# A change to a kernel

A Trainium2 kernel in raw Bass. Each change is traced through the code before it is run; then its result is given, and at the end why.

## The inputs

From the reference program:

~~~python
D_MODEL = 1024
BATCH = 1
SEQ = 256
DEPTH = 1
DEC_BATCH = 8
DEC_SEQ = 1
PAST_LEN = 2048
PAGE_SIZE = 128
N_BRANCH = 4
BR_WIDTH = D_MODEL // 2
N_GROUPS = 4
GROUP_CH = BR_WIDTH // N_GROUPS
CHUNK = 128
CONV_B_WIDTH = 3
POOL_WINDOWS = (2, 4, 8, 16)
POOL_STATE = max(POOL_WINDOWS) - 1
CONF_WIDTH = 31
N_EXPERTS = 64
TOP_K = 8
N_EXPERT_GROUPS = 8
TOPK_GROUPS = 4
D_EXPERT = D_MODEL // 4
D_SHARED = D_EXPERT
ROUTED_SCALE = 2.5
EPS = 1e-6
A_COLS = 2 * BR_WIDTH
B_COLS = 3 * BR_WIDTH
C_COLS = BR_WIDTH
D_COLS = 2 * BR_WIDTH
G_COLS = N_BRANCH * D_MODEL
IN_COLS = A_COLS + B_COLS + C_COLS + D_COLS + G_COLS
IN_SPLITS = (A_COLS, A_COLS + B_COLS, A_COLS + B_COLS + C_COLS, A_COLS + B_COLS + C_COLS + D_COLS)
kernel_name = "hybrid_gated_conv_pool_chunkmlp_moe_decoder_step"
~~~

The reference program's inputs, by name, type and shape:

~~~text
x_prompt: float32 [1, 256, 1024]
x_sample: float32 [8, 1, 1024]
state_conv: float32 [1, 8, 2, 512]
state_pool: float32 [1, 8, 15, 512]
state_conf: float32 [1, 8, 30, 512]
c_prompt: float32 [1, 1024]
c_sample: float32 [8, 1024]
ada_w: float32 [1, 1024, 6144]
ada_b: float32 [1, 6144]
norm1_g: float32 [1, 1024]
norm2_g: float32 [1, 1024]
w_in: float32 [1, 1024, 8192]
sgu_ln_g: float32 [1, 512]
sgu_ln_b: float32 [1, 512]
sgu_w: float32 [1, 4, 128, 128]
sgu_b: float32 [1, 4, 128]
conv_w: float32 [1, 3, 512]
pool_w: float32 [1, 4, 128, 128]
pool_scale: float32 [1, 512]
conf_w: float32 [1, 31, 512]
conf_b: float32 [1, 512]
conf_ln_g: float32 [1, 512]
conf_ln_b: float32 [1, 512]
w_branch: float32 [1, 4, 512, 1024]
w_out: float32 [1, 1024, 1024]
router_w: float32 [1, 1024, 64]
router_bias: float32 [1, 64]
e_gate: float32 [1, 64, 1024, 256]
e_up: float32 [1, 64, 1024, 256]
e_down: float32 [1, 64, 256, 1024]
s_gate: float32 [1, 1024, 256]
s_up: float32 [1, 1024, 256]
s_down: float32 [1, 256, 1024]
final_g: float32 [1024]
~~~

## The kernel

This version passes the check below. Parts that the changes do not touch are left out, as marked.

~~~python
from contextlib import ExitStack
import numpy as np
import concourse.bass as bass
from concourse import mybir
F32 = mybir.dt.float32
I32 = mybir.dt.int32
ALU = mybir.AluOpType
ACT = mybir.ActivationFunctionType
AX = mybir.AxisListType
P = 128
D = 1024
KT = D // P
BR = D // 2
CT = BR // P
SEQ = 256
NS = 8
TOK = SEQ + NS
TILES = [(0, P), (P, P), (2 * P, NS)]
NC_ROWS = NS + 1
HC, HP, HF = 2, 15, 30
NE = 64
NG = 8
TOPG = 4
FE = D // 4
EPS = 1e-6
ROUTED_SCALE = 2.5
BLK = 512
RING = 3
NBANK = 8
R_CONFW, R_CONVW, R_CONFB, R_CLNG, R_CLNB, R_PSC, R_N1G = 0, 31, 34, 35, 36, 37, 38
NPROW = 40
BLOCKS = ([("ada", j) for j in range(4)]
# ... lines 33 to 36 left out
SLOT = {b: i for i, b in enumerate(BLOCKS)}
BR_ORDER = (2, 1, 0, 3)
# ... lines 39 to 76 left out
JOBS = jobs_of_mixer()
JOB = {name: i for i, name in enumerate(JOBS)}
def bank_of(name):
    return JOB[name] % NBANK, JOB[name] // NBANK
LAST_JOB = {}
# ... lines 82 to 94 left out
BIG = 4096.0
CAP = P
ROUNDS = -(-TOK // CAP)
UNROLL = 4
NPARAM = 8
SLOTF = 2 * KT * FE + 2 * D
def bass_decoder_step(nc, x_prompt, x_sample, state_conv, state_pool, state_conf, c_prompt, c_sample,
# ... lines 102 to 107 left out
    with ExitStack() as ctx:
        def sb(name, shape, dt=F32):
            return ctx.enter_context(nc.sbuf_tensor(name, shape, dt))
        def sem(name):
            return ctx.enter_context(nc.semaphore(name))
        psum = ctx.enter_context(nc.psum_tensor("psum", [P, NBANK, 512], F32))
# ... lines 114 to 117 left out
        def take(n):
            at = used[0]
            used[0] += n
            assert used[0] <= 2 * SLOTF
            return early[:, at:at + n]
# ... lines 123 to 132 left out
        xn = sb("xn", [P, 3, D])
        hT = sb("hT", [P, KT, TOK])
        mod = sb("mod", [NC_ROWS, 4 * D])
        bc = sb("bc", [P, 4, D])
# ... lines 137 to 173 left out
        tok8 = sb("tok8", [P, 3])
        epsc = sb("epsc", [P, 1])
        gm = sb("gm", [P, 3, NG, 8])
        gs = sb("gs", [P, 3, NG])
        cmp_ = sb("cmp_", [P, 3, NG, NG])
        trig = sb("trig", [P, NG, NG])
        tokid = sb("tokid", [P, 3])
        valid = sb("valid", [P, 3])
        cnt_f = sb("cnt_f", [P, 1])
        cnt_i = sb("cnt_i", [P, 1], I32)
        lst = sb("lst", [P, 4])
        idx = sb("idx", [P, UNROLL, 3], I32)
        gcol = sb("gcol", [P, UNROLL, 1])
        hist = mT[:, :, :].rearrange("p k t -> p (k t)")[:, 0:4 * BR].rearrange("p (n c) -> p n c", n=4)
        hTf = hT[:, :, :].rearrange("p k t -> p (k t)")
        prow = hTf[0:NPROW, 0:BR]
        wsr = hTf[:, BR:2 * BR].rearrange("p (g q) -> p g q", g=CT)
        st_rows = bc[:, 3, :].rearrange("p (a c) -> p a c", a=2)
        st_conf, st_conv, st_pool = st_rows[:, 0, :], st_rows[:, 1, :], bc[:, 1, 0:BR]
        y_rows = mT[:, :, :].rearrange("p k t -> p (k t)")[:, 0:2 * D].rearrange("p (b d) -> p b d", b=2)
        xg = xn[:, 0:2, :]
        xnf = xn[:, :, :].rearrange("p t d -> p (t d)")
        sums = xnf[:, 0:544].rearrange("p (a n) -> p a n", a=2)
        prod = xnf[:, 544:784].rearrange("p (s h) -> p s h", s=NS)
        stat = xnf[:, 784:784 + 2 * TOK].rearrange("p (a t) -> p a t", a=2)
        silu = hTf[:, 0:512].rearrange("p (b f) -> p b f", b=2)
        act = hTf[:, 512:1024].rearrange("p (b f) -> p b f", b=2)
        actT = hTf[:, 1024:1536].rearrange("p (b j c) -> p b j c", b=2, j=2)
        mTf = mT[:, :, :].rearrange("p k t -> p (k t)")
        sh_act = mTf[:, 0:256]
        sh_actT = mTf[:, 256:512].rearrange("p (j c) -> p j c", j=2)
        sh_silu = mTf[:, 512:768]
        fing = bc[:, 0, :]
        oh = bc[:, 1, 0:6 * P].rearrange("p (b t c) -> p b t c", b=2, t=3)
        bank_full = [sem(f"bank_full{b}") for b in range(NBANK)]
        bank_free = [sem(f"bank_free{b}") for b in range(NBANK)]
        ring_full = [sem(f"ring_full{s}") for s in range(RING)]
        names = """cnt_ready ld_mod2 mrg_ready sh_load dn_done x_xt x_w moe_done fin_ready
                   out_done pool_chain consts ld_stage wg_masked states_done v_ready st_stored h2_ready
                   h2_stored x2_ready ld_fin lst_ready xt_done dma_may_go ys_act ys_dve x_idx
                   x_gat x_y x_sc c_silu x_norm h_ready ws_ready ld_param pooled_ready
                   g2_rows dconv_ready sq_ready ya_ready sel_ready oh_ready list_done xgt_act xgt_dve
                   act_ready gu_done actT_ready tact_done x_oh x_list x_xgt x_gu x_act
                   x_tact x_actT x_dn act_chain ld_c ld_x x_sq v_mean v_std
                   dn_ready yd_ready x2_sq sh_silu_ready silu_ready x_silu fin_red fin_sq dve_chain
                   ld_mod sg_used""".split()
        S = {n: sem(n) for n in names}
        fin_ld = [sem(f"fin_ld{t}") for t in range(3)]
        gathered = [sem(f"gathered{b}") for b in range(2)]
        scattered = [sem(f"scattered{b}") for b in range(2)]
        gu_full = [sem(f"gu_full{s}") for s in range(UNROLL)]
        down_full = [sem(f"down_full{s}") for s in range(UNROLL)]
        def col(c, r, n=P):
            return prm[0:n, c, r:r + 1]
        def await_full(eng, name):
            b, before = bank_of(name)
            eng.wait_ge(bank_full[b], before + 1)
            return psum[:, b, :]
        def free(ins, name):
            return ins.then_inc(bank_free[bank_of(name)[0]], 1)
        def await_freed(eng, name):
            b, before = bank_of(name)
            eng.wait_ge(bank_free[b], before + 1)
        def need(eng, sem_, value):
            if not isinstance(value, int) or value > 0:
                eng.wait_ge(sem_, value)
        def block_source(kind, j):
            if kind == "ada":
                return ada_w[0, :, j * BLK:(j + 1) * BLK].rearrange("(k p) n -> p k n", p=P)
            if kind == "win":
                return w_in[0, :, j * BLK:(j + 1) * BLK].rearrange("(k p) n -> p k n", p=P)
            if kind == "br":
                return w_branch[0, j].rearrange("(k p) n -> p k n", p=P)
            return w_out[0, :, j * BLK:(j + 1) * BLK].rearrange("(k p) n -> p k n", p=P)
        def ring_view(kind, j):
            k = CT if kind == "br" else KT
            return ring[:, SLOT[kind, j] % RING, :].rearrange("p (k n) -> p k n", k=k)
# ... lines 251 to 257 left out
        def extra_passes(eng, step):
            eng.wait_ge(S["cnt_ready"], 1)
            longest = eng.value_load(cnt_i[0:1, 0:1], min_val=0, max_val=TOK)
            with eng.If(longest > CAP):
                for r in range(1, ROUNDS):
                    with eng.Fori(0, NE) as e:
                        step(r, e, NE * (r - 1) + e)
        block = ctx.enter_context(nc.Block())
        @block.sync
        def _(sp):
# ... lines 268 to 278 left out
            def load_expert(e, s):
                sp.dma_start(wexp[:, s, 0:2048], gate_v[e]).then_inc(gu_full[s], 16)
                sp.dma_start(wexp[:, s, 2048:4096], up_v[e]).then_inc(gu_full[s], 16)
                sp.dma_start(wexp[:, s, 4096:6144], down_v[e]).then_inc(down_full[s], 16)
# ... lines 283 to 288 left out
            with sp.Fori(1, NE // UNROLL) as i:
                for s in range(UNROLL):
                    sp.wait_ge(S["dn_done"], UNROLL * i + (s - 3))
                    for w, base, f, n in ((e_gate, 0, gu_full[s], 2048), (e_up, 2048, gu_full[s], 2048),
                                          (e_down, 4096, down_full[s], 2048)):
                        view = {0: gate_v, 2048: up_v, 4096: down_v}[base]
                        sp.dma_start(wexp[:, s, base:base + n], view[bass.ds(UNROLL * i + s, 1)].rearrange("e p n -> (e p) n")).then_inc(f, 16)
            def extra(r, e, n):
                sp.wait_ge(S["x_xt"], n + 1)
                for at, view in ((0, gate_v), (2048, up_v), (4096, down_v)):
                    sp.dma_start(wexp[:, 0, at:at + 2048], view[bass.ds(e, 1)].rearrange("e p n -> (e p) n")).then_inc(S["x_w"], 16)
            sp.wait_ge(S["dn_done"], NE)
            extra_passes(sp, extra)
# ... lines 302 to 306 left out
                dst = y_sample[:, 0, :] if t == 2 else y_prompt[0, t0:t0 + n, :]
                sp.dma_start(dst, x_sb[0:n, t, :]).then_inc(S["out_done"], 16)
            sp.wait_ge(S["out_done"], 3 * 16)
        @block.gpsimd
        def _(pool):
            n_chain = [0]
            def link(ins):
                n_chain[0] += 1
                ins.then_inc(S["pool_chain"], 1)
                pool.wait_ge(S["pool_chain"], n_chain[0])
            g = nc.gpsimd
            g.memset(ident[:], 0.0)
            g.memset(sel8[:], 0.0)
            g.memset(ones[:], 1.0)
            g.memset(cmean[:], 1.0 / BR)
            g.memset(lower[:], 1.0)
            g.memset(trig[:], 1.0)
            link(g.memset(valid[:], 1.0))
            g.affine_select(out=ident[:], in_=ident[:], compare_op=ALU.not_equal, fill=1.0, base=0,
                            pattern=[[-1, P]], channel_multiplier=1).then_inc(S["consts"], 1)
            g.affine_select(out=sel8[:], in_=sel8[:], compare_op=ALU.not_equal, fill=1.0, base=-NS,
                            pattern=[[0, P]], channel_multiplier=1)
            g.affine_select(out=lower[:], in_=lower[:], compare_op=ALU.is_ge, fill=0.0, base=-1,
                            pattern=[[1, P]], channel_multiplier=-1)
            g.affine_select(out=trig[:], in_=trig[:], compare_op=ALU.is_ge, fill=0.0, base=-1,
# ... lines 332 to 342 left out
            g.memset(sc[:], 0.0).then_inc(S["consts"], 1)
            pool.wait_ge(S["ld_stage"], 12 * 16)
            g.affine_select(out=wsr, in_=wsr, compare_op=ALU.is_ge, fill=0.0, base=0,
                            pattern=[[0, CT], [-1, P]], channel_multiplier=1).then_inc(S["wg_masked"], 1)
            with nc.allow_non_contiguous_dma(reason="history rows"):
                g.dma_start(conv_s[0, :, 0:HC - 1, :], state_conv[0, :, 1:HC, :]).then_inc(S["states_done"], 16)
                g.dma_start(pool_s[0, :, 0:HP - 1, :], state_pool[0, :, 1:HP, :]).then_inc(S["states_done"], 16)
                g.dma_start(conf_s[0, :, 0:HF - 1, :], state_conf[0, :, 1:HF, :]).then_inc(S["states_done"], 16)
            pool.wait_ge(S["v_ready"], 1)
            g.dma_start(chunk_v_s[0, :, 0, :], v_sb[0:NS, 2, :]).then_inc(S["states_done"], 16)
            for name, rows, h, prompt, sample in (("st_conf", st_conf, HF, conf_p, conf_s), ("st_conv", st_conv, HC, conv_p, conv_s),
                                                  ("st_pool", st_pool, HP, pool_p, pool_s)):
                await_freed(pool, name)
                g.dma_start(prompt[0, 0], rows[0:h, :]).then_inc(S["st_stored"], 16)
                g.dma_start(sample[0, :, h - 1, :], rows[h:h + NS, :]).then_inc(S["st_stored"], 16)
            pool.wait_ge(S["h2_ready"], 1)
            g.dma_start(h_table[0:SEQ].rearrange("(t p) d -> p t d", p=P), xn[:, 0:2, :]).then_inc(S["h2_stored"], 16)
            g.dma_start(h_table[SEQ:TOK], xn[0:NS, 2, :]).then_inc(S["h2_stored"], 16)
            pool.wait_ge(S["x2_ready"], 6)
            g.dma_start(fing, final_g.rearrange("(a d) -> a d", a=1).to_broadcast([P, D])).then_inc(S["ld_fin"], 16)
            pool.wait_ge(S["h2_stored"], 32)
            last_token, last_result = pool.alloc_register("last_token"), pool.alloc_register("last_result")
            pool.reg_mov(last_token, TOK - 1)
            pool.reg_mov(last_result, 8 * TOK - 1)
            def gather(i, j):
                e = UNROLL * i + j
                pool.wait_ge(S["lst_ready"], e + 1)
                need(pool, S["xt_done"], e - 1)
                if isinstance(e, int) and e == 0:
                    await_full(pool, ("h2T", KT - 1))
                pool.sem_inc(S["dma_may_go"], 1)
                g.indirect_dma_start(out=xg[:, j % 2, :], out_offset=None, in_=h_table,
                                     in_offset=bass.IndirectOffsetOnAxis(ap=idx[:, j % 4, 0:1].bitcast(mybir.dt.uint32), axis=0),
                                     bounds_check=last_token, oob_is_err=False).then_inc(gathered[j % 2], 16)
            def scatter(i, j):
                e = UNROLL * i + j
                pool.wait_ge(S["ys_act"], e + 1)
                pool.wait_ge(S["ys_dve"], e + 1)
                pool.sem_inc(S["dma_may_go"], 1)
                g.indirect_dma_start(out=y_table, out_offset=bass.IndirectOffsetOnAxis(ap=idx[:, j % 4, 2:3].bitcast(mybir.dt.uint32), axis=0),
                                     in_=y_rows[:, j % 2, :], in_offset=None,
                                     bounds_check=last_result, oob_is_err=False).then_inc(scattered[j % 2], 16)
            gather(0, 0)
            gather(0, 1)
            def body(i, first=False, last=False):
                for j in range(UNROLL):
                    if not (first and j == 0):
                        scatter(i if j else i - 1, (j - 1) % UNROLL)
                    if not (last and j >= 2):
                        gather(i if j < 2 else i + 1, (j + 2) % UNROLL)
            body(0, first=True)
            with pool.Fori(1, NE // UNROLL - 1) as i:
                body(i)
            body(NE // UNROLL - 1, last=True)
            scatter(NE // UNROLL - 1, UNROLL - 1)
            pool.wait_ge(scattered[0], 16 * (NE // 2))
            pool.wait_ge(scattered[1], 16 * (NE // 2))
            def extra(r, e, n):
                pool.wait_ge(S["x_idx"], n + 1)
                pool.sem_inc(S["dma_may_go"], 1)
                g.indirect_dma_start(out=xg[:, 0, :], out_offset=None, in_=h_table,
                                     in_offset=bass.IndirectOffsetOnAxis(ap=idx[:, 0, 0:1].bitcast(mybir.dt.uint32), axis=0),
                                     bounds_check=last_token, oob_is_err=False).then_inc(S["x_gat"], 16)
                pool.wait_ge(S["x_y"], n + 1)
                pool.sem_inc(S["dma_may_go"], 1)
                g.indirect_dma_start(out=y_table, out_offset=bass.IndirectOffsetOnAxis(ap=idx[:, 0, 2:3].bitcast(mybir.dt.uint32), axis=0),
                                     in_=y_rows[:, 0, :], in_offset=None,
                                     bounds_check=last_result, oob_is_err=False).then_inc(S["x_sc"], 16)
                pool.wait_ge(S["x_sc"], 16 * n + 16)
            extra_passes(pool, extra)
            pool.sem_inc(S["moe_done"], 1)
            pool.wait_ge(S["states_done"], 4 * 16)
            pool.wait_ge(S["st_stored"], 6 * 16)
        @block.tensor
        def _(pe):
            mm = nc.tensor.matmul
            def claim(name):
                b, before = bank_of(name)
                need(pe, bank_free[b], before)
                return psum[:, b, :]
            def full(ins, name):
                ins.then_inc(bank_full[bank_of(name)[0]], 1)
            def weights(kind, j):
                i = SLOT[kind, j]
                pe.wait_ge(ring_full[i % RING], 16 * (i // RING + 1))
                return ring_view(kind, j)
            def turn(out, src, rows):
                return nc.tensor.transpose(out, src, ident[0:rows, 0:rows])
            pe.wait_ge(S["consts"], 2)
            pe.wait_ge(S["c_silu"], 1)
            out = claim("cT")
            for k in range(KT):
# ... lines 435 to 451 left out
            def ada(j):
                w = weights("ada", j)
                out = claim(("ada", j))
                await_freed(pe, "cT")
                for k in range(KT):
                    last = mm(out[0:NC_ROWS, :], cT[:, k, :], w[:, k, :], start=(k == 0), stop=(k == KT - 1))
                full(last, ("ada", j))
# ... lines 459 to 464 left out
            full(last, "modT")
            pe.wait_ge(S["x_norm"], 3)
            for k in range(KT):
                out = claim(("hT", k))
# ... lines 469 to 471 left out
            w = weights("win", 1)
            pe.wait_ge(S["h_ready"], KT)
            for t, (t0, n) in enumerate(TILES):
                out = claim(("v", t))
# ... lines 476 to 478 left out
            def columns(j, names):
                w = weights("win", j)
                for c, name in enumerate(names):
                    out = claim(name)
                    for k in range(KT):
                        last = mm(out[:, 0:TOK], w[:, k, c * P:(c + 1) * P], hT[:, k, :], start=(k == 0), stop=(k == KT - 1))
                    full(last, name)
            def state(name, made_of, src, at, n):
                await_freed(pe, made_of)
                out = claim(name)
                for c in range(CT):
                    last = turn(out[0:n, c * P:(c + 1) * P], src[:, c, at:at + n], P)
                full(last, name)
# ... lines 492 to 499 left out
            pe.wait_ge(S["v_ready"], 1)
            pe.wait_ge(S["ws_ready"], 1)
            for c in range(CT):
                out = claim(("sg", c))
# ... lines 504 to 506 left out
                full(last, ("sg", c))
            pe.wait_ge(S["ld_param"], NPARAM * 16)
            pe.wait_ge(S["pooled_ready"], CT)
            for c in range(CT):
                out = claim(("pw", c))
                full(mm(out[:, 0:TOK], poolw[:, c, :], ybr[:, 2, c, :], start=True, stop=True), ("pw", c))
            for j in range(4, 12):
                ada(j)
                if j % 2:
                    i = (j - 5) // 2
                    await_freed(pe, ("ada", j))
                    if i == 2:
                        pe.wait_ge(S["g2_rows"], 1)
                    for h in range(2):
                        out = claim(("bc", i, h))
                        at = i * D + h * BLK
                        full(mm(out, sel8[:, :], mod[:, at:at + BLK], start=True, stop=True), ("bc", i, h))
            for n, k in enumerate(BR_ORDER):
                if k == 0:
                    pe.wait_ge(S["dconv_ready"], 1)
                    out = claim("cmean")
                    for c in range(CT):
                        last = mm(out[:, 0:TOK], cmean[:, :], dcv[:, c, :], start=(c == 0), stop=(c == CT - 1))
                    full(last, "cmean")
                if k == 3:
                    pe.wait_ge(S["sq_ready"], 1)
                    out = claim("cvar")
                    for c in range(CT):
# ... lines 535 to 543 left out
                else:
                    pe.wait_ge(S["ya_ready" if k == 0 else "yd_ready"], CT)
                for d in range(KT):
                    out = claim(("pr", k, d))
# ... lines 548 to 559 left out
            for k in range(KT):
# ... lines 561 to 563 left out
                full(last, ("h2T", k))
            await_freed(pe, ("h2T", KT - 1))
            out = claim("logit")
            for t, (t0, n) in enumerate(TILES):
# ... lines 568 to 570 left out
            def shared_up(t):
                t0, n = TILES[t]
                out = claim(("sgu", t))
                for k in range(KT):
                    last = mm(out[0:n, :], hT[:, k, t0:t0 + n], w_gu[1][:, k], start=(k == 0), stop=(k == KT - 1))
                full(last, ("sgu", t))
            pe.wait_ge(S["sh_load"], 48)
            shared_up(0)
            shared_up(1)
            pe.wait_ge(S["sel_ready"], 1)
            out = claim("slot")
            for t in range(3):
# ... lines 583 to 602 left out
            for b in range(NBANK):
                uses = len([1 for name in JOBS if bank_of(name)[0] == b])
                pe.wait_ge(bank_free[b], uses)
            def token_list(i, j):
                e = UNROLL * i + j
                pe.wait_ge(S["oh_ready"], e + 1)
                need(pe, S["lst_ready"], e)
                for t in range(3):
                    rhs = tab[:, t, :, :].rearrange("p e c -> p (e c)")
                    rhs = rhs[:, 3 * e:3 * e + 3] if isinstance(e, int) else rhs[:, bass.ds(3 * e, 3)]
                    last = mm(psum[:, 7, 0:3], oh[:, j % 2, t, :], rhs, start=(t == 0), stop=(t == 2))
                last.then_inc(S["list_done"], 1)
            def turn_rows(i, j):
                e = UNROLL * i + j
                pe.wait_ge(gathered[j % 2], 16 * (2 * i + j // 2 + 1))
                need(pe, S["xgt_act"], e)
                need(pe, S["xgt_dve"], e)
                for k in range(KT):
                    last = turn(psum[:, 5 + k // 4, (k % 4) * P:(k % 4 + 1) * P], xg[:, j % 2, k:D:KT], P)
                last.then_inc(S["xt_done"], 1)
            def up(i, j, ks):
                e = UNROLL * i + j
                if ks[0] == 0:
                    pe.wait_ge(gu_full[j], 32 * (i + 1))
                    pe.wait_ge(S["xgt_act"], e + 1)
                    pe.wait_ge(S["xgt_dve"], e + 1)
                    need(pe, S["act_ready"], e - 1)
                for k in ks:
                    last = mm(psum[:, j % 2, :], xgT[:, j % 2, k, :], w_gu[j][:, k], start=(k == 0), stop=(k == KT - 1))
                if ks[-1] == KT - 1:
                    last.then_inc(S["gu_done"], 1)
            def turn_act(i, j):
                e = UNROLL * i + j
                pe.wait_ge(S["act_ready"], e + 1)
                need(pe, S["actT_ready"], e)
                for h in range(2):
                    last = turn(psum[:, 2, h * P:(h + 1) * P], act[:, j % 2, h:FE:2], P)
                last.then_inc(S["tact_done"], 1)
            def down(i, j):
                e = UNROLL * i + j
                pe.wait_ge(S["actT_ready"], e + 1)
                pe.wait_ge(down_full[j], 16 * (i + 1))
                need(pe, S["ys_act"], e)
                need(pe, S["ys_dve"], e)
                for h in range(2):
                    for f in range(2):
                        last = mm(psum[:, 3 + h, :], actT[:, j % 2, f, :], w_dn[j][:, f, h * BLK:(h + 1) * BLK],
                                  start=(f == 0), stop=(f == 1))
                last.then_inc(S["dn_done"], 1)
            def body(i, first=False, last=False):
                for j in range(UNROLL):
                    prev = not (first and j == 0)
                    pi, pj = (i if j else i - 1), (j - 1) % UNROLL
                    up(i, j, range(0, 4))
                    if prev:
                        turn_act(pi, pj)
                    up(i, j, range(4, KT))
                    if prev:
                        down(pi, pj)
                    if not (last and j == UNROLL - 1):
                        turn_rows(i if j < 3 else i + 1, (j + 1) % UNROLL)
                    if not (last and j >= 2):
                        token_list(i if j < 2 else i + 1, (j + 2) % UNROLL)
            token_list(0, 0)
            token_list(0, 1)
            turn_rows(0, 0)
            body(0, first=True)
            with pe.Fori(1, NE // UNROLL - 1) as i:
                body(i)
            body(NE // UNROLL - 1, last=True)
            turn_act(NE // UNROLL - 1, UNROLL - 1)
            down(NE // UNROLL - 1, UNROLL - 1)
            def extra(r, e, n):
                pe.wait_ge(S["x_oh"], n + 1)
                for t in range(3):
                    rhs = tab[:, t, :, :].rearrange("p e c -> p (e c)")[:, bass.ds(3 * e, 3)]
                    last = mm(psum[:, 7, 0:3], oh[:, 0, t, :], rhs, start=(t == 0), stop=(t == 2))
                last.then_inc(S["x_list"], 1)
                pe.wait_ge(S["x_gat"], 16 * n + 16)
                for k in range(KT):
                    last = turn(psum[:, 5 + k // 4, (k % 4) * P:(k % 4 + 1) * P], xg[:, 0, k:D:KT], P)
                last.then_inc(S["x_xt"], 1)
                pe.wait_ge(S["x_xgt"], n + 1)
                pe.wait_ge(S["x_w"], 48 * n + 48)
                for k in range(KT):
                    last = mm(psum[:, 0, :], xgT[:, 0, k, :], w_gu[0][:, k], start=(k == 0), stop=(k == KT - 1))
                last.then_inc(S["x_gu"], 1)
                pe.wait_ge(S["x_act"], n + 1)
                for h in range(2):
                    last = turn(psum[:, 2, h * P:(h + 1) * P], act[:, 0, h:FE:2], P)
                last.then_inc(S["x_tact"], 1)
                pe.wait_ge(S["x_actT"], n + 1)
                for h in range(2):
                    for f in range(2):
                        last = mm(psum[:, 3 + h, :], actT[:, 0, f, :], w_dn[0][:, f, h * BLK:(h + 1) * BLK], start=(f == 0), stop=(f == 1))
                last.then_inc(S["x_dn"], 1)
            extra_passes(pe, extra)
        @block.scalar
        def _(ac):
            n_chain = [0]
            def link(ins):
                n_chain[0] += 1
                ins.then_inc(S["act_chain"], 1)
                ac.wait_ge(S["act_chain"], n_chain[0])
            def load(dst, src, name):
                ac.dma_start(dst, src).then_inc(S[name], 16)
            F = nc.scalar.activation
# ... lines 710 to 732 left out
            load(bc[0:NC_ROWS, 2, :], norm2_g.to_broadcast([NC_ROWS, D]), "ld_param")
            ac.wait_ge(S["ld_c"], 32)
            F(crow[:, :], crow[:, :], ACT.Silu).then_inc(S["c_silu"], 1)
            def row_norm(src_sem, value, done):
                ac.wait_ge(src_sem, value)
                for t, (t0, n) in enumerate(TILES):
                    last = F(xn[0:n, t, :], x_sb[0:n, t, :], ACT.Square, accum_out=st[0:n, t, 0:1])
                link(last)
                F(st[:, :, 1], st[:, :, 0], ACT.Sqrt, scale=1.0 / D, bias=epsc[:, 0:1]).then_inc(done, 1)
            ac.wait_ge(S["consts"], 2)
            row_norm(S["ld_x"], 32, S["x_sq"])
            for t, (t0, n) in enumerate(TILES):
                b = await_full(ac, ("v", t))
                free(F(v_sb[0:n, t, :], b[0:n, :], ACT.Gelu), ("v", t))
            ac.wait_ge(S["v_mean"], 1)
            F(st[:, :, 6], st[:, :, 5], ACT.Sqrt, bias=epsc[:, 0:1]).then_inc(S["v_std"], 1)
            def z_out(j, func, dst, reader):
                for c in range(CT):
                    b = await_full(ac, ("z", j, c))
                    if reader:
                        await_freed(ac, ("z", reader, c))
                    free(F(dst(c), b[:, 0:TOK], func), ("z", j, c))
            def state_rows(name, rows, n):
                b = await_full(ac, name)
                free(F(rows[0:n, :], b[0:n, :], ACT.Copy), name)
# ... lines 758 to 766 left out
            def spread_out(i):
                for h in range(2):
                    b = await_full(ac, ("bc", i, h))
                    if i in (1, 3):
                        ac.wait_ge(S["st_stored"], 6 * 16)
                    free(F(bc[:, i, h * BLK:(h + 1) * BLK], b[:, :], ACT.Copy), ("bc", i, h))
            for i in range(4):
                spread_out(i)
            for n, k in enumerate(BR_ORDER):
                if k == 0:
                    await_freed(ac, "cmean")
                    F(tmpT[:, :, :], dcv[:, :, :], ACT.Square).then_inc(S["sq_ready"], 1)
                if k == 3:
                    b = await_full(ac, "cvar")
                    free(F(stat[:, 0, :], b[:, 0:TOK], ACT.Sqrt, bias=epsc[:, 0:1]), "cvar")
                    ac.wait_ge(S["dn_ready"], 1)
                    for c in range(CT):
                        F(ybr[:, 3, c, :], dcv[:, c, :], ACT.Silu, scale=col(c, R_CLNG), bias=col(c, R_CLNB)).then_inc(S["yd_ready"], 1)
                for d in range(KT):
                    b = await_full(ac, ("zg", k, d))
# ... lines 787 to 790 left out
            for k in range(KT):
                b = await_full(ac, ("h2T", k))
                free(F(hT[:, k, :], b[:, 0:TOK], ACT.Copy), ("h2T", k))
            b = await_full(ac, "logit")
# ... lines 795 to 797 left out
            for t, (t0, n) in enumerate(TILES):
                b = await_full(ac, ("sgu", t))
                if t:
                    await_freed(ac, ("sgu", t - 1))
                F(sh_silu[0:n, :], b[0:n, 0:FE], ACT.Silu).then_inc(S["sh_silu_ready"], 1)
                b = await_full(ac, ("saT", t))
                if t:
# ... lines 805 to 809 left out
            def rows_out(i, j):
                e = UNROLL * i + j
                ac.wait_ge(S["xt_done"], e + 1)
                need(ac, S["gu_done"], e - 1)
                F(xgT[:, j % 2, 0:4, :], psum[:, 5, :].rearrange("p (k c) -> p k c", k=4), ACT.Copy).then_inc(S["xgt_act"], 1)
            def act_turned(i, j):
                e = UNROLL * i + j
                ac.wait_ge(S["tact_done"], e + 1)
                need(ac, S["dn_done"], e - 1)
                F(actT[:, j % 2], psum[:, 2, 0:2 * P].rearrange("p (h c) -> p h c", h=2), ACT.Copy).then_inc(S["actT_ready"], 1)
            def y_out(i, j):
                e = UNROLL * i + j
                ac.wait_ge(S["dn_done"], e + 1)
                need(ac, scattered[j % 2], 16 * (2 * i + j // 2))
                F(y_rows[:, j % 2, 0:BLK], psum[:, 3, :], ACT.Copy).then_inc(S["ys_act"], 1)
            def body(i, first=False, last=False):
                for j in range(UNROLL):
                    prev = not (first and j == 0)
                    pi, pj = (i if j else i - 1), (j - 1) % UNROLL
                    e = UNROLL * i + j
                    if prev:
                        act_turned(pi, pj)
                    ac.wait_ge(S["gu_done"], e + 1)
                    need(ac, S["act_ready"], e - 1)
                    F(silu[:, j % 2, :], psum[:, j % 2, 0:FE], ACT.Silu).then_inc(S["silu_ready"], 1)
                    if prev:
                        y_out(pi, pj)
                    if not (last and j == UNROLL - 1):
                        rows_out(i if j < 3 else i + 1, (j + 1) % UNROLL)
# ... lines 839 to 845 left out
            def extra(r, e, n):
                ac.wait_ge(S["x_gu"], n + 1)
                F(silu[:, 0, :], psum[:, 0, 0:FE], ACT.Silu).then_inc(S["x_silu"], 1)
                ac.wait_ge(S["x_tact"], n + 1)
                F(actT[:, 0], psum[:, 2, 0:2 * P].rearrange("p (h c) -> p h c", h=2), ACT.Copy).then_inc(S["x_actT"], 1)
# ... lines 851 to 856 left out
        def _(ve):
            n_chain = [0]
            V = nc.vector
            def mark(ins):
                n_chain[0] += 1
                ins.then_inc(S["dve_chain"], 1)
                return n_chain[0]
            def link(ins):
                ve.wait_ge(S["dve_chain"], mark(ins))
# ... lines 866 to 873 left out
                V.tensor_scalar(xn[0:n, t, :], x_sb[0:n, t, :], st[0:n, t, 2:3], None, ALU.mult).then_inc(S["x_norm"], 1)
# ... lines 875 to 890 left out
            def ada_out(j):
                b = await_full(ve, ("ada", j))
                at = (j % 4 if j < 4 else j - 4) * BLK
                ins = V.tensor_tensor(mod[:, at:at + BLK], b[0:NC_ROWS, :], mod[:, at:at + BLK], ALU.add)
                return ins
# ... lines 896 to 911 left out
                V.tensor_tensor(hT[:, k, SEQ:TOK], hT[:, k, SEQ:TOK], S1[:, k, 0:NS], ALU.add).then_inc(S["h_ready"], 1)
# ... lines 913 to 965 left out
                V.scalar_tensor_tensor(ybr[:, 2, c, SEQ:], part, 1.0 / win, new, ALU.mult, ALU.subtract).then_inc(S["pooled_ready"], 1)
# ... lines 967 to 976 left out
                V.tensor_tensor(ybr[:, 0, c, :], ybr[:, 0, c, :], tmpT[:, c, :], ALU.mult).then_inc(S["ya_ready"], 1)
# ... lines 978 to 981 left out
            def conf_taps(h0, h1):
                for h in range(h0, h1):
                    for c in range(CT):
                        w = col(c, R_CONFW + h)
                        if h == 0:
                            taps[c] = mark(V.tensor_scalar(dcv[:, c, 0:SEQ], gluP[:, c, 0:SEQ], w, col(c, R_CONFB), ALU.mult, ALU.add))
                        else:
                            ve.wait_ge(S["dve_chain"], taps[c])
                            taps[c] = mark(V.scalar_tensor_tensor(dcv[:, c, 0:SEQ], gluP[:, c, h:h + SEQ], w, dcv[:, c, 0:SEQ], ALU.mult, ALU.add))
            for j in range(4, 12):
# ... lines 992 to 994 left out
                if j == 9:
                    await_freed(ve, ("ada", 9))
                    V.scalar_tensor_tensor(mod[:, 2 * D:3 * D], mod[:, 2 * D:3 * D], 1.0, bc[0:NC_ROWS, 2, :], ALU.add, ALU.mult).then_inc(S["g2_rows"], 1)
                conf_taps(4 * (j - 4), min(4 * (j - 3), HF + 1))
            for c in range(CT):
# ... lines 1000 to 1003 left out
                last = V.tensor_scalar(dcv[:, c, SEQ:], dcv[:, c, SEQ:], col(c, R_CONFB), None, ALU.add)
            last.then_inc(S["dconv_ready"], 1)
            for n, k in enumerate(BR_ORDER):
                if k == 0:
                    b = await_full(ve, "cmean")
                    ve.wait_ge(S["dconv_ready"], 1)
                    free(V.tensor_tensor(dcv[:, :, :], dcv[:, :, :], b[:, 0:TOK].unsqueeze(1).to_broadcast([P, CT, TOK]), ALU.subtract), "cmean")
                if k == 3:
                    await_freed(ve, "cvar")
                    link(V.reciprocal(stat[:, 1, :], stat[:, 0, :]))
                    V.tensor_tensor(dcv[:, :, :], dcv[:, :, :], stat[:, 1:2, :].to_broadcast([P, CT, TOK]), ALU.mult).then_inc(S["dn_ready"], 1)
                for d in range(KT):
                    b = await_full(ve, ("pr", k, d))
# ... lines 1017 to 1019 left out
                    else:
# ... lines 1021 to 1025 left out
                        else:
                            ins.then_inc(S["sg_used"], 1)
                if 0 < n < 3:
                    ve.wait_ge(S["sg_used"], n * KT)
            def rows_of(i, t, n, a, b):
                return mod[0:n, i * D + a:i * D + b] if t == 2 else bc[0:n, i, a:b]
            for j in range(2):
                for t, (t0, n) in enumerate(TILES):
                    b = await_full(ve, ("mix", j, t))
                    if j == t == 0:
                        await_freed(ve, ("bc", 0, 1))
                    a = slice(j * BLK, (j + 1) * BLK)
                    free(V.tensor_tensor(xn[0:n, t, a], b[0:n, :], rows_of(0, t, n, a.start, a.stop), ALU.mult), ("mix", j, t))
                    await_freed(ve, ("mix", j, t))
                    V.tensor_tensor(x_sb[0:n, t, a], x_sb[0:n, t, a], xn[0:n, t, a], ALU.add).then_inc(S["x2_ready"], 1)
            ve.wait_ge(S["x2_sq"], 1)
            link(V.reciprocal(st[:, :, 2], st[:, :, 1]))
            await_freed(ve, ("bc", 2, 1))
            for t, (t0, n) in enumerate(TILES):
                link(V.scalar_tensor_tensor(xn[0:n, t, :], x_sb[0:n, t, :], st[0:n, t, 2:3], rows_of(2, t, n, 0, D), ALU.mult, ALU.mult))
# ... lines 1046 to 1075 left out
            link(V.tensor_tensor(sel[:], sel[:], msk[:], ALU.not_equal))
            V.tensor_tensor(sel[:], sel[:], valid[:].unsqueeze(2).to_broadcast([P, 3, NE]), ALU.mult).then_inc(S["sel_ready"], 1)
            ve.wait_ge(S["sel_ready"], 1)
            def shared_act(t):
                t0, n = TILES[t]
                b = await_full(ve, ("sgu", t))
                ve.wait_ge(S["sh_silu_ready"], t + 1)
                if t:
                    await_full(ve, ("saT", t - 1))
                free(V.tensor_tensor(sh_act[0:n, :], b[0:n, FE:2 * FE], sh_silu[0:n, :], ALU.mult), ("sgu", t))
# ... lines 1086 to 1106 left out
            await_freed(ve, "slot")
            V.tensor_copy(cnt_i[:], cnt_f[:]).then_inc(S["cnt_ready"], 1)
            def one_hot(i, j):
                e = UNROLL * i + j
                need(ve, S["list_done"], e - 1)
                for t in range(3):
                    p = posm[:, t, e:e + 1] if isinstance(e, int) else posm[:, t, bass.ds(e, 1)]
                    last = V.tensor_scalar(oh[:, j % 2, t, :], iota_f[:], p, None, ALU.is_equal)
                last.then_inc(S["oh_ready"], 1)
            def list_out(i, j):
                e = UNROLL * i + j
                ve.wait_ge(S["list_done"], e + 1)
                need(ve, scattered[j % 2], 16 * (2 * i + j // 2 - 1))
                V.tensor_scalar(idx[:, j, :], psum[:, 7, 0:3], BIG, None, ALU.add)
                V.tensor_copy(gcol[:, j, :], psum[:, 7, 1:2]).then_inc(S["lst_ready"], 1)
            def rows_out(i, j):
                e = UNROLL * i + j
                ve.wait_ge(S["xt_done"], e + 1)
                need(ve, S["gu_done"], e - 1)
                V.tensor_copy(xgT[:, j % 2, 4:8, :], psum[:, 6, :].rearrange("p (k c) -> p k c", k=4)).then_inc(S["xgt_dve"], 1)
            def gated(i, j):
                e = UNROLL * i + j
                ve.wait_ge(S["silu_ready"], e + 1)
                need(ve, S["tact_done"], e - 1)
                V.scalar_tensor_tensor(act[:, j % 2, :], psum[:, j % 2, FE:2 * FE], gcol[:, j, :], silu[:, j % 2, :],
                                       ALU.mult, ALU.mult).then_inc(S["act_ready"], 1)
            def y_out(i, j):
                e = UNROLL * i + j
                ve.wait_ge(S["dn_done"], e + 1)
                need(ve, scattered[j % 2], 16 * (2 * i + j // 2))
                V.tensor_copy(y_rows[:, j % 2, BLK:2 * BLK], psum[:, 4, :]).then_inc(S["ys_dve"], 1)
            def body(i, first=False, last=False):
                for j in range(UNROLL):
                    prev = not (first and j == 0)
                    pi, pj = (i if j else i - 1), (j - 1) % UNROLL
                    if not (last and j >= 2):
                        one_hot(i if j < 2 else i + 1, (j + 2) % UNROLL)
                    gated(i, j)
                    if prev:
                        y_out(pi, pj)
                    if not (last and j == UNROLL - 1):
                        rows_out(i if j < 3 else i + 1, (j + 1) % UNROLL)
                    if not (last and j >= 2):
                        list_out(i if j < 2 else i + 1, (j + 2) % UNROLL)
            one_hot(0, 0)
            one_hot(0, 1)
            shared_act(1)
            shared_act(2)
            list_out(0, 0)
            list_out(0, 1)
            rows_out(0, 0)
            body(0, first=True)
            with ve.Fori(1, NE // UNROLL - 1) as i:
                body(i)
            body(NE // UNROLL - 1, last=True)
            y_out(NE // UNROLL - 1, UNROLL - 1)
            def extra(r, e, n):
                for t in range(3):
                    last = V.tensor_scalar(oh[:, 0, t, :], iota_f[:], posm[:, t, bass.ds(e, 1)], float(-CAP * r), ALU.subtract, ALU.is_equal)
                last.then_inc(S["x_oh"], 1)
                ve.wait_ge(S["x_list"], n + 1)
                V.tensor_scalar(idx[:, 0, :], psum[:, 7, 0:3], BIG, None, ALU.add)
                V.tensor_copy(gcol[:, 0, :], psum[:, 7, 1:2]).then_inc(S["x_idx"], 1)
                ve.wait_ge(S["x_xt"], n + 1)
                V.tensor_copy(xgT[:, 0, :, :], psum[:, 5:7, :].rearrange("p b (k c) -> p (b k) c", k=4)).then_inc(S["x_xgt"], 1)
                ve.wait_ge(S["x_silu"], n + 1)
                V.scalar_tensor_tensor(act[:, 0, :], psum[:, 0, FE:2 * FE], gcol[:, 0, :], silu[:, 0, :], ALU.mult, ALU.mult).then_inc(S["x_act"], 1)
                ve.wait_ge(S["x_dn"], n + 1)
                V.tensor_copy(y_rows[:, 0, :].rearrange("p (b n) -> p b n", b=2), psum[:, 3:5, :]).then_inc(S["x_y"], 1)
                ve.wait_ge(S["x_sc"], 16 * n + 16)
            extra_passes(ve, extra)
            await_freed(ve, ("bc", 3, 1))
            for t, (t0, n) in enumerate(TILES):
                ve.wait_ge(fin_ld[t], 16)
                link(V.tensor_reduce(xn[0:n, t, :], fin_y[0:n, t].rearrange("p r d -> p d r"), AX.X, ALU.add))
                link(V.tensor_tensor(xn[0:n, t, :], xn[0:n, t, :], shared[0:n, t, :], ALU.add))
                link(V.tensor_tensor(xn[0:n, t, :], xn[0:n, t, :], rows_of(3, t, n, 0, D), ALU.mult))
                V.tensor_tensor(x_sb[0:n, t, :], x_sb[0:n, t, :], xn[0:n, t, :], ALU.add).then_inc(S["fin_red"], 1)
            ve.wait_ge(S["ld_fin"], 16)
            for t, (t0, n) in enumerate(TILES):
                ve.wait_ge(S["fin_sq"], t + 1)
                link(V.reciprocal(st[0:n, t, 2:3], st[0:n, t, 1:2]))
                V.scalar_tensor_tensor(x_sb[0:n, t, :], x_sb[0:n, t, :], st[0:n, t, 2:3], fing[0:n, :], ALU.mult, ALU.mult).then_inc(S["fin_ready"], 1)
_INS = ["x_prompt", "x_sample", "state_conv", "state_pool", "state_conf", "c_prompt", "c_sample",
# ... lines 1191 to 1194 left out
_OUTS = [(1, SEQ, D), (NS, 1, D), (1, 1, HC, BR), (1, 1, HP, BR), (1, 1, HF, BR),
         (1, NS, HC, BR), (1, NS, HP, BR), (1, NS, HF, BR), (1, NS, 1, BR)]
def kernel(**inputs):
# ... lines 1198 to 1201 left out
    for name in _INS:
        a = np.ascontiguousarray(inputs[name])
        arrays[f"in_{name}"] = a
        args.append(nc.dram_tensor(f"in_{name}", a.shape, F32, kind="ExternalInput").ap())
    for i, shape in enumerate(_OUTS):
        args.append(nc.dram_tensor(f"out_{i}", shape, F32, kind="ExternalOutput").ap())
    args.append(nc.dram_tensor("h_table", (TOK, D), F32, kind="Internal").ap())
    args.append(nc.dram_tensor("y_table", (TOK * 8, D), F32, kind="Internal").ap())
# ... lines 1210 to 1213 left out
~~~

## The check

Each version is built for the chip and then run in the instruction-level simulator with its race detector on. The run must end, and the outputs must be finite and agree with the reference within bounds. A version can fail by a data race, a semaphore race, a deadlock, NaN or inf, wrong values, a read of memory that it has not written, or a refusal by the build. The simulator fills memory that was never written with NaN and refuses most reads of bytes that still belong to an earlier tile. The race detector takes semaphore waits and drains, with what follows from them, as order. Queue order serves between TensorE's matmuls and transposes, except in the row-tile case below; on another engine it does not order a compute instruction's write after an earlier compute instruction's read, whatever the distance. It also counts as data races, when nothing orders them, two engines on one PSUM bank and 32-partition quadrant, reads included; two matmuls from different row tiles of one tiling mode into one bank and quadrant; and two Pool instructions in which different Q7 cores both read or both write the same 16 partitions, the cores being counted from each operand's start partition. A wait on an engine's compute instruction covers its earlier compute instructions. Most reads of SBUF or PSUM bytes last written under another tensor's name are refused, padding included.

## Change 1, to the kernel above

~~~diff
--- before.py
+++ after.py
@@ -183,6 +183,7 @@
         cnt_i = sb("cnt_i", [P, 1], I32)
         lst = sb("lst", [P, 4])
         idx = sb("idx", [P, UNROLL, 3], I32)
+        scatter_row = sb("scatter_row", [P, UNROLL, 1], I32)
         gcol = sb("gcol", [P, UNROLL, 1])
         hist = mT[:, :, :].rearrange("p k t -> p (k t)")[:, 0:4 * BR].rearrange("p (n c) -> p n c", n=4)
         hTf = hT[:, :, :].rearrange("p k t -> p (k t)")
@@ -191,7 +192,7 @@
         st_rows = bc[:, 3, :].rearrange("p (a c) -> p a c", a=2)
         st_conf, st_conv, st_pool = st_rows[:, 0, :], st_rows[:, 1, :], bc[:, 1, 0:BR]
         y_rows = mT[:, :, :].rearrange("p k t -> p (k t)")[:, 0:2 * D].rearrange("p (b d) -> p b d", b=2)
-        xg = xn[:, 0:2, :]
+        xg = [xn[:, 0, :], xn[:, 1, :], xn[:, 2, :], bc[:, 2, :]]
         xnf = xn[:, :, :].rearrange("p t d -> p (t d)")
         sums = xnf[:, 0:544].rearrange("p (a n) -> p a n", a=2)
         prod = xnf[:, 544:784].rearrange("p (s h) -> p s h", s=NS)
@@ -210,16 +211,16 @@
         ring_full = [sem(f"ring_full{s}") for s in range(RING)]
         names = """cnt_ready ld_mod2 mrg_ready sh_load dn_done x_xt x_w moe_done fin_ready
                    out_done pool_chain consts ld_stage wg_masked states_done v_ready st_stored h2_ready
-                   h2_stored x2_ready ld_fin lst_ready xt_done dma_may_go ys_act ys_dve x_idx
-                   x_gat x_y x_sc c_silu x_norm h_ready ws_ready ld_param pooled_ready
-                   g2_rows dconv_ready sq_ready ya_ready sel_ready oh_ready list_done xgt_act xgt_dve
-                   act_ready gu_done actT_ready tact_done x_oh x_list x_xgt x_gu x_act
-                   x_tact x_actT x_dn act_chain ld_c ld_x x_sq v_mean v_std
-                   dn_ready yd_ready x2_sq sh_silu_ready silu_ready x_silu fin_red fin_sq dve_chain
-                   ld_mod sg_used""".split()
+                   h2_stored x2_ready ld_fin lst_ready xt_done dma_may_go scatter_row_ready ys_act ys_dve
+                   x_idx x_gat x_y x_sc c_silu x_norm h_ready ws_ready ld_param
+                   pooled_ready g2_rows dconv_ready sq_ready ya_ready sel_ready oh_ready list_done xgt_act
+                   xgt_dve act_ready gu_done actT_ready tact_done x_oh x_list x_xgt x_gu
+                   x_act x_tact x_actT x_dn act_chain ld_c ld_x x_sq v_mean
+                   v_std dn_ready yd_ready x2_sq sh_silu_ready silu_ready x_silu fin_red fin_sq
+                   dve_chain ld_mod sg_used""".split()
         S = {n: sem(n) for n in names}
         fin_ld = [sem(f"fin_ld{t}") for t in range(3)]
-        gathered = [sem(f"gathered{b}") for b in range(2)]
+        gathered = [sem(f"gathered{b}") for b in range(UNROLL)]
         scattered = [sem(f"scattered{b}") for b in range(2)]
         gu_full = [sem(f"gu_full{s}") for s in range(UNROLL)]
         down_full = [sem(f"down_full{s}") for s in range(UNROLL)]
@@ -316,6 +317,7 @@
                 pool.wait_ge(S["pool_chain"], n_chain[0])
             g = nc.gpsimd
             g.memset(ident[:], 0.0)
+            g.memset(xn[:, 2, :], 0.0)
             g.memset(sel8[:], 0.0)
             g.memset(ones[:], 1.0)
             g.memset(cmean[:], 1.0 / BR)
@@ -367,29 +369,29 @@
             def gather(i, j):
                 e = UNROLL * i + j
                 pool.wait_ge(S["lst_ready"], e + 1)
-                need(pool, S["xt_done"], e - 1)
-                if isinstance(e, int) and e == 0:
-                    await_full(pool, ("h2T", KT - 1))
+                need(pool, S["xt_done"], e - 3)
                 pool.sem_inc(S["dma_may_go"], 1)
-                g.indirect_dma_start(out=xg[:, j % 2, :], out_offset=None, in_=h_table,
-                                     in_offset=bass.IndirectOffsetOnAxis(ap=idx[:, j % 4, 0:1].bitcast(mybir.dt.uint32), axis=0),
-                                     bounds_check=last_token, oob_is_err=False).then_inc(gathered[j % 2], 16)
+                g.indirect_dma_start(out=xg[j], out_offset=None, in_=h_table,
+                                     in_offset=bass.IndirectOffsetOnAxis(ap=idx[:, j, 0:1].bitcast(mybir.dt.uint32), axis=0),
+                                     bounds_check=last_token, oob_is_err=False).then_inc(gathered[j], 16)
             def scatter(i, j):
                 e = UNROLL * i + j
+                pool.wait_ge(S["scatter_row_ready"], e + 1)
                 pool.wait_ge(S["ys_act"], e + 1)
                 pool.wait_ge(S["ys_dve"], e + 1)
                 pool.sem_inc(S["dma_may_go"], 1)
-                g.indirect_dma_start(out=y_table, out_offset=bass.IndirectOffsetOnAxis(ap=idx[:, j % 4, 2:3].bitcast(mybir.dt.uint32), axis=0),
+                g.indirect_dma_start(out=y_table, out_offset=bass.IndirectOffsetOnAxis(ap=scatter_row[:, j, :].bitcast(mybir.dt.uint32), axis=0),
                                      in_=y_rows[:, j % 2, :], in_offset=None,
                                      bounds_check=last_result, oob_is_err=False).then_inc(scattered[j % 2], 16)
-            gather(0, 0)
-            gather(0, 1)
+            await_full(pool, ("h2T", KT - 1))
+            for j in range(UNROLL):
+                gather(0, j)
             def body(i, first=False, last=False):
                 for j in range(UNROLL):
                     if not (first and j == 0):
                         scatter(i if j else i - 1, (j - 1) % UNROLL)
-                    if not (last and j >= 2):
-                        gather(i if j < 2 else i + 1, (j + 2) % UNROLL)
+                    if not last:
+                        gather(i + 1, j)
             body(0, first=True)
             with pool.Fori(1, NE // UNROLL - 1) as i:
                 body(i)
@@ -400,7 +402,7 @@
             def extra(r, e, n):
                 pool.wait_ge(S["x_idx"], n + 1)
                 pool.sem_inc(S["dma_may_go"], 1)
-                g.indirect_dma_start(out=xg[:, 0, :], out_offset=None, in_=h_table,
+                g.indirect_dma_start(out=xg[0], out_offset=None, in_=h_table,
                                      in_offset=bass.IndirectOffsetOnAxis(ap=idx[:, 0, 0:1].bitcast(mybir.dt.uint32), axis=0),
                                      bounds_check=last_token, oob_is_err=False).then_inc(S["x_gat"], 16)
                 pool.wait_ge(S["x_y"], n + 1)
@@ -614,11 +616,11 @@
                 last.then_inc(S["list_done"], 1)
             def turn_rows(i, j):
                 e = UNROLL * i + j
-                pe.wait_ge(gathered[j % 2], 16 * (2 * i + j // 2 + 1))
+                pe.wait_ge(gathered[j], 16 * (i + 1))
                 need(pe, S["xgt_act"], e)
                 need(pe, S["xgt_dve"], e)
                 for k in range(KT):
-                    last = turn(psum[:, 5 + k // 4, (k % 4) * P:(k % 4 + 1) * P], xg[:, j % 2, k:D:KT], P)
+                    last = turn(psum[:, 5 + k // 4, (k % 4) * P:(k % 4 + 1) * P], xg[j][:, k:D:KT], P)
                 last.then_inc(S["xt_done"], 1)
             def up(i, j, ks):
                 e = UNROLL * i + j
@@ -661,10 +663,10 @@
                         down(pi, pj)
                     if not (last and j == UNROLL - 1):
                         turn_rows(i if j < 3 else i + 1, (j + 1) % UNROLL)
-                    if not (last and j >= 2):
-                        token_list(i if j < 2 else i + 1, (j + 2) % UNROLL)
-            token_list(0, 0)
-            token_list(0, 1)
+                    if not last:
+                        token_list(i + 1, j)
+            for j in range(UNROLL):
+                token_list(0, j)
             turn_rows(0, 0)
             body(0, first=True)
             with pe.Fori(1, NE // UNROLL - 1) as i:
@@ -680,7 +682,7 @@
                 last.then_inc(S["x_list"], 1)
                 pe.wait_ge(S["x_gat"], 16 * n + 16)
                 for k in range(KT):
-                    last = turn(psum[:, 5 + k // 4, (k % 4) * P:(k % 4 + 1) * P], xg[:, 0, k:D:KT], P)
+                    last = turn(psum[:, 5 + k // 4, (k % 4) * P:(k % 4 + 1) * P], xg[0][:, k:D:KT], P)
                 last.then_inc(S["x_xt"], 1)
                 pe.wait_ge(S["x_xgt"], n + 1)
                 pe.wait_ge(S["x_w"], 48 * n + 48)
@@ -1116,9 +1118,15 @@
             def list_out(i, j):
                 e = UNROLL * i + j
                 ve.wait_ge(S["list_done"], e + 1)
-                need(ve, scattered[j % 2], 16 * (2 * i + j // 2 - 1))
+                need(ve, S["scatter_row_ready"], e - 3)
+                need(ve, S["act_ready"], e - 3)
                 V.tensor_scalar(idx[:, j, :], psum[:, 7, 0:3], BIG, None, ALU.add)
                 V.tensor_copy(gcol[:, j, :], psum[:, 7, 1:2]).then_inc(S["lst_ready"], 1)
+            def keep_scatter_row(i, j):
+                e = UNROLL * i + j
+                ve.wait_ge(S["lst_ready"], e + 1)
+                need(ve, scattered[j % 2], 16 * (2 * i + j // 2 - 1))
+                V.tensor_copy(scatter_row[:, j, :], idx[:, j, 2:3]).then_inc(S["scatter_row_ready"], 1)
             def rows_out(i, j):
                 e = UNROLL * i + j
                 ve.wait_ge(S["xt_done"], e + 1)
@@ -1139,21 +1147,24 @@
                 for j in range(UNROLL):
                     prev = not (first and j == 0)
                     pi, pj = (i if j else i - 1), (j - 1) % UNROLL
-                    if not (last and j >= 2):
-                        one_hot(i if j < 2 else i + 1, (j + 2) % UNROLL)
+                    if not last:
+                        one_hot(i + 1, j)
+                    keep_scatter_row(i, j)
                     gated(i, j)
                     if prev:
                         y_out(pi, pj)
                     if not (last and j == UNROLL - 1):
                         rows_out(i if j < 3 else i + 1, (j + 1) % UNROLL)
-                    if not (last and j >= 2):
-                        list_out(i if j < 2 else i + 1, (j + 2) % UNROLL)
+                    if not last:
+                        list_out(i + 1, j)
             one_hot(0, 0)
             one_hot(0, 1)
             shared_act(1)
             shared_act(2)
-            list_out(0, 0)
-            list_out(0, 1)
+            for j in range(UNROLL):
+                list_out(0, j)
+                if j < 2:
+                    one_hot(0, j + 2)
             rows_out(0, 0)
             body(0, first=True)
             with ve.Fori(1, NE // UNROLL - 1) as i:
~~~

### Trace

1. The diff, in order.
- `scatter_row [P, UNROLL, 1]` I32 is new: 16 bytes per partition.
- `xg` becomes a list of four views: `xn[:, 0..2, :]` and `bc[:, 2, :]`.
- Semaphore `scatter_row_ready` is new; `gathered` grows from 2 to 4.
- Pool gains `g.memset(xn[:, 2, :], 0.0)`.
- `gather` waits `xt_done` at e-3, uses slot j, and its h2T wait moves before the prologue; four gathers are issued there, then one four experts ahead.
- `scatter` reads `scatter_row[:, j, :]` and waits `scatter_row_ready`.
- PE: `turn_rows` waits `gathered[j]` at 16(i+1); `token_list` runs four ahead.
- DVE: `list_out` has new waits; `keep_scatter_row` is new; `one_hot` and `list_out` run four ahead.
- `extra` uses `xg[0]`.

2. New storage and operands. Three more semaphores join a count below the 256 on the core, of which some are reserved; 16 bytes is a small growth. `scatter_row[:, j, :]` has shape [P, 1], as `idx[:, j, 2:3]` had. The copy is int32 to int32 on VectorE; the Trainium skill's VectorE page says compute is fp32 and exact only below 2^24, and the values here are 4096 at most. `xg[j][:, k:D:KT]` gives 128 columns with stride 8, the same shape as before. All are legal.

3. Is every byte of the new gather slots written before PE reads it? Out-of-bounds indices skip rows, so stale content is read.
- Slots 0 and 1: `xn` tiles 0 and 1 are written on all 128 partitions.
- Slot 2: tile 2 has only 8 rows from normal work; the memset fills all 128.
- Slot 3: `spread_out(2)` writes `bc[:, 2, ...]` from `b[:, :]`, all 128 partitions, both halves.

All these bytes stay under the names `xn` and `bc`, and all are finite.

4. Does the memset race with the early users of `xn`? It is issued before the `ident` affine_select and the `sc` memset, the increments of `consts`. ACT executes `ac.wait_ge(S["consts"], 2)` before `row_norm`, which writes `xn`, and DVE's later write follows ACT. A wait on Pool's compute instruction covers its earlier compute instructions. The aliases `sums`, `prod` and `stat` end at element 784 + 528 = 1312, short of tile 2 at 2048. No unordered pair appears.

5. May the first gathers overwrite tile 2 and `bc[:, 2]`? Their last printed reads are the h2 `scalar_tensor_tensor` (before `h2_ready`), the store of `xn[0:NS, 2, :]`, and PE's h2T transposes. Pool waits `h2_ready` 1, `h2_stored` 32 and `await_full(pool, ("h2T", KT - 1))` before `gather(0, 0)`. `fing` is `bc[:, 0]`, `oh` is `bc[:, 1]`, and the gate rows at the end are `bc[:, 3]`. Lines 1046 to 1075 are left out, so any further use there cannot be checked.

6. Slot reuse of `xg`. `gather(1, 0)` has e = 4 and waits `xt_done` 1, so turn_rows(0) has read slot 0. A middle one, e = 33, waits 30, thus turn_rows(29), same slot 1. The last, e = 63, waits 60. `turn_rows(i, j)` waits 16(i+1) on `gathered[j]`, and only one gather per semaphore is in flight, because the next needs this turn. That meets the DMA page's warning about two DMAs sharing a semaphore.

7. Slot reuse of `idx` and `gcol`. `list_out` at e overwrites what e-4 used. Three old readers exist: the copy, `gated`, and the gather's index read. `scatter_row_ready` at e-3 covers keep(e-4); `act_ready` at e-3 covers gated(e-4). Is the gather's read of `idx[:, j, 0:1]` covered, since no wait names it? act_ready(e-4) follows silu, up, `xgt_act`, turn_rows(e-4) and its full `gathered[j]` count, so that DMA has ended. For e = 4 the values are 1 and 1, both supplied by keep(0) and gated(0) earlier in the same trip.

8. Slot reuse of `scatter_row`. keep(e) waits `scattered[j % 2]` at 16(2i + j//2 - 1). For e = 4 that is 16: scatter(0) is done. For e = 6 it is 32: scatters 0 and 2 are done. For e = 63, 16·30 = 480 counts odd scatters through 59. At most one scatter per parity is in flight: `y_out(e)` waits for 16(2i + j//2) before the next can be issued. The copy itself waits `lst_ready` e+1, after the `idx` write. `scatter(e)` waits `scatter_row_ready` e+1, so it reads finished rows.

9. `oh` and bank 7. `one_hot(e)` waits `list_done` e-1, so token_list(e-2) has left the same `oh` buffer. Prologue on DVE: one_hot 0, 1; list_out 0; one_hot 2 (list_done 1); list_out 1; one_hot 3 (list_done 2); list_out 2, 3. PE: token_list(1) waits `lst_ready` 1, token_list(2) waits 2, token_list(3) waits 3; each is given by the preceding list_out. Reads and writes of bank 7 alternate, so no bank collision arises.

10. Could the steady loop lock up? Take trip e.
- DVE one_hot(e+4) needs `list_done` e+3, from token_list(e+2) in PE trip e-2.
- keep(e) needs scatter(e-4), issued in Pool trip e-3.
- gated(e) needs up(e), which needs rows_out of DVE trip e-1.
- y_out(e-1) needs down(e-1), which precedes turn_rows and token_list in PE trip e.
- rows_out(e+1) needs turn_rows(e+1), whose gather was issued in Pool trip e-3.
- list_out(e+4) needs token_list(e+4) of PE trip e, whose `oh` was made at the top of DVE trip e.
- Pool: scatter(e-1) waits keep(e-1) and the y copies; gather(e+4) then waits list_out(e+4) and turn_rows(e), neither of which needs a later Pool instruction.

No cycle forms.

11. Ends. `body(0)` handles e = 4..7, Fori 1..14 handles 8..63, and the last body issues none, giving 64 lists, gathers and scatters. Pool still waits 16·32 on both `scattered`. `extra` overwrites `idx[:, 0, :]`: is keep(60) finished? y_out(63) waited `dn_done` 64, which passed through `act_ready` 64, hence gated(63), issued after keep(63). Gather(60) ended with turn_rows(60). In `extra`, scatter still reads `idx[:, 0, 2:3]`, written there and reported by `x_idx`.

12. The removed `scattered` wait in `list_out` guarded the scatter's read of `idx`; that read moved to `scatter_row`, guarded in step 8. The final DVE writes of `xn` come after rows_out(63), which waited `xt_done` 64.

13. Weighing: no fault was met. The riskiest new access is the gather into `bc[:, 2, :]` and `xn[:, 2, :]`, closed by the waits on `h2_ready`, `h2_stored` and `await_full(pool, ("h2T", KT - 1))`, with the memset supplying the unwritten rows. Only left-out lines leave doubt. The forecast is a pass.

Verdict before the run: it passes the check (chance of passing: 87 in 100).

### Result

The version passed the check.

## Why change 1 passed

A near version failed with a data race:

~~~text
RaceCondition: Single-core race (core 0)
WRITE(gcol) without proper synchronization with prior op READ(gcol) which is DVE instruction #478, but this WRITE is only synchronized with DVE instructions through #477.
Prior Instruction I-3895 : DVE TensorScalarPtr wait:S[silu_ready]>=1 out=[dt.float32@hT_set+512:[[2112, 128], [1, 256]]] in=[dt.float32@psum_set+256:[[4096, 128], [1, 256]], dt.float32@gcol_set:[[4, 128], [1, 1]], dt.float32@hT_set:[[2112, 128], [1, 256]]] op0=AluOpType.mult reverse0=False op1=AluOpType.mult reverse1=False apply_transpose=False is_tensor_scalar_addr=False is_scalar_tensor_tensor=True is_tensor_tensor_scan=False negate_second_output=False  update:S[act_ready]++1
[cut]
~~~

From that version to this one:

~~~diff
--- before.py
+++ after.py
@@ -1120,4 +1120,5 @@
                 ve.wait_ge(S["list_done"], e + 1)
                 need(ve, S["scatter_row_ready"], e - 3)
+                need(ve, S["act_ready"], e - 3)
                 V.tensor_scalar(idx[:, j, :], psum[:, 7, 0:3], BIG, None, ALU.add)
                 V.tensor_copy(gcol[:, j, :], psum[:, 7, 1:2]).then_inc(S["lst_ready"], 1)
~~~

The change could most easily have broken at the reuse of `gcol` in `list_out`. The passing kernel's wait on `scattered[j % 2]` there required scatter(e-4). That scatter follows `ys_dve`, `dn_done`, `actT_ready` and `act_ready`, so it ordered gated(e-4) too. The change moves this wait into `keep_scatter_row`, and `need(ve, S["act_ready"], e - 3)` takes its place.

The near version lacks only that line. Its message names READ(gcol) in DVE instruction #478, I-3895, which waits `silu_ready` >= 1 and raises `act_ready`: gated(0). The WRITE is likely the `gcol` copy of `list_out` for e = 4, the first reuse of slot 0. Its synchronization through #477 fits `scatter_row_ready` >= 1, reached by `keep_scatter_row(0, 0)`, issued just before `gated`. With the added line, e = 4 waits `act_ready` >= 1, which covers gated(0).

The deciding rule is the check's: VectorE queue order does not order a write after an earlier read. The message shows it applied. The Trainium skill's PSUM page calls VectorE's queue strict FIFO, but it states no write-after-read guarantee. Whether the near version would fail on a chip was not run.

The trace in hindsight. Step 7 decided it: it lists `gated` among the old readers of the slot and closes it with "`act_ready` at e-3 covers gated(e-4)", giving 1 at e = 4. Recounted: scatter waits of 16, 32 and 480, and experts 8..63 for the Fori, all hold.

Step 5 rests partly on left-out lines, since the increment of `h2_ready` is not printed; it says so for lines 1046 to 1075. The pass settles that doubt and the deadlock question of step 10 for the simulator's run. Whether the `extra` passes ran is not shown.

To carry over. When a change moves a wait on a late consumer out of a function that refills several buffers, list every reader that wait covered, including readers on the same VectorE queue, and check that a remaining wait covers each one.
